# A change to a kernel

A Trainium2 kernel in Tile. Each change is traced through the code before it is run; then its result is given, and at the end why.

## The inputs

From the reference program:

~~~python
D_MODEL = 1024
BATCH = 1
SEQ = 1024
DEPTH = 1
DEC_BATCH = 8
DEC_SEQ = 8
PAST_LEN = 256
PAGE_SIZE = 128
RET_HEADS = 4
RET_DK = 128
RET_DV = 256
RET_QK = RET_HEADS * RET_DK
RET_V = RET_HEADS * RET_DV
RET_CHUNK = 128
ROPE_BASE = 10000.0
POOL_WINDOWS = (2, 4, 8, 16)
POOL_GROUPS = 4
POOL_GDIM = 128
POOL_WIDTH = POOL_GROUPS * POOL_GDIM
POOL_BUF = 15
NSA_HEADS = 8
NSA_KV_HEADS = 2
NSA_GROUP = NSA_HEADS // NSA_KV_HEADS
NSA_DH = 64
NSA_WIDTH = NSA_HEADS * NSA_DH
NSA_KV = NSA_KV_HEADS * NSA_DH
L_CMP = 32
L_SEL = 64
N_SEL = 16
WINDOW = 512
Q_BLOCK = 128
FORCE_SCORE = 1e4
N_BUCKETS = 32
MAX_DIST = 128
EPS = 1e-6
IN_SIZES = (RET_QK, RET_QK, RET_V, RET_V,
            POOL_WIDTH, POOL_WIDTH,
            NSA_WIDTH, NSA_KV, NSA_KV, NSA_KV, NSA_KV, NSA_KV, NSA_KV, 3 * NSA_HEADS, NSA_WIDTH,
            3 * D_MODEL)
D_IN = sum(IN_SIZES)
kernel_name = "hybrid_retention_pool_nsa_decoder_step"
~~~

The reference program's inputs, by name, type and shape:

~~~text
x_prompt: float32 [1, 1024, 1024]
x_sample: float32 [8, 8, 1024]
state_ret: float32 [1, 8, 4, 128, 256]
state_pool: float32 [1, 8, 15, 512]
cache_win: float32 [1, 8, 256, 2, 2, 64]
cache_cmp: float32 [1, 20, 128, 2, 2, 64]
cache_sel: float32 [1, 20, 128, 2, 2, 64]
page_table: int32 [8, 2]
norm_gain: float32 [1, 1024]
w_in: float32 [1, 1024, 8984]
w_pool: float32 [1, 4, 128, 128]
pool_scale: float32 [1, 512]
pe_cmp: float32 [1, 32, 2, 2, 64]
w_ck: float32 [1, 64, 64]
w_cv: float32 [1, 64, 64]
w_br_a: float32 [1, 1024, 1024]
w_br_b: float32 [1, 512, 1024]
w_br_c: float32 [1, 512, 1024]
w_out: float32 [1, 1024, 1024]
rel_bias: float32 [32, 8]
final_gain: float32 [1024]
~~~

## The kernel

This version passes the check below. Parts that the changes do not touch are left out, as marked.

~~~python
# ... lines 1 to 5 stand in the diff
from concourse import mybir
F32 = mybir.dt.float32
F16 = mybir.dt.float16
BF16 = mybir.dt.bfloat16
I32 = mybir.dt.int32
AF = mybir.ActivationFunctionType
ALU = mybir.AluOpType
PSUM = bass.MemoryType.PSUM
DRAM = bass.MemoryType.DRAM
P = 128
# ... lines 16 to 30 left out
C_RET = 0
C_RG = 2048
C_PU = 3072
C_PG = 3584
C_NQ = 4096
C_KV = 4608
C_NG = 5400
C_MG = 5912
# ... lines 39 to 43 left out
def shape_constants():
# ... lines 45 to 80 left out
    c["c_rv"] = rv.astype(f32)
    sm = np.zeros((64, 4), f32)
    sm[js, js // 8 % 4] = 1.0
    c["c_seq"] = sm
    pc = np.zeros((P, 4, 16), np.float64)
    for g, w in enumerate((2, 4, 8, 16)):
# ... lines 87 to 92 stand in the diff
        self.nc = tc.nc
        self.d = d
        self.ctx = ctx
        self.stage = stage
        self.n = 0
        self.post = None
    def nm(self, s):
        self.n += 1
        return f"{s}_{self.n}"
    def pool(self, es, name, bufs=1, space=None, side=None):
        kw = {"reuse_waits": "tile"}
        if space is not None:
            kw["space"] = space
        if side is not None:
            kw["side"] = side
        return es.enter_context(self.tc.tile_pool(name=name, bufs=bufs, **kw))
    def run(self):
        ctx = self.ctx
        right = ExitStack()
        self.setup(ctx)
        with ExitStack() as es:
            self.kvstore(es)
            with ExitStack() as e1:
                self.phase_kv(e1)
            rp = self.pool(right, "gate", side="right")
            self.ga = rp.tile([P, 8, 17, 2, 64], F16, name="ga")
            self.gc = rp.tile([P, 4, 17, 2, 64], F16, name="gc")
# ... lines 120 to 128 stand in the diff
                self.retention(es, self.pool(es, "rps", bufs=1, space=PSUM))
            self.gb = self.pool(right, "gbp", side="right").tile([P, 4, 17, 2, 64], F16, name="gb")
            with ExitStack() as es:
                ps = self.pool(es, "sps", bufs=1, space=PSUM)
                sp = self.pool(es, "smp", bufs=1)
                pool = self.pooling(es, ps)
                next(pool)
                self.sample_attention(sp, ps)
                next(pool, None)
        with ExitStack() as es:
            self.output(es, right)
        if self.post:
            self.post(self)
    def wsplit(self, hi, lo, raw):
        nc = self.nc
        nc.scalar.activation(hi, raw, AF.Copy, scale=WS)
        nc.vector.scalar_tensor_tensor(lo, raw, WS, hi, op0=ALU.mult, op1=ALU.subtract)
    def load_c(self, *srcs):
        nc = self.nc
        raw = self.wp.tile([P, 1024], F32, tag="raw", name=self.nm("raw"), bufs=3)
        o = 0
        for src in srcs:
            n = src.shape[0]
            nc.sync.dma_start(raw[:, o:o + n].rearrange("p (k c) -> p k c", c=P),
                              src.rearrange("(k p) c -> p k c", p=P))
            o += n
        hi = self.wp.tile([P, 8, P], F16, tag="whi", name=self.nm("whi"), bufs=3)
        lo = self.wp.tile([P, 8, P], F16, tag="wlo", name=self.nm("wlo"), bufs=3)
        self.wsplit(hi.rearrange("p k c -> p (k c)"), lo.rearrange("p k c -> p (k c)"), raw)
        return hi, lo
    def load_t(self, pool, cols, tag, bufs, out=None, spare=(), between=None):
        nc = self.nc
        n = sum(x[1] for x in cols)
        hi, lo = out or [pool.tile([P, 8, n], F16, tag=tag + x, name=self.nm(tag + x), bufs=bufs) for x in "hl"]
        w = self.d["w_in"][0]
        for k in range(8):
# ... lines 165 to 169 left out
                raw = self.wp.tile([P, 1024], F32, tag="raw", name=self.nm("raw"), bufs=3)
            o = 0
            for c0, m in cols:
                nc.sync.dma_start(raw[:, o:o + m], w[k * P:(k + 1) * P, c0:c0 + m])
                o += m
            self.wsplit(hi[:, k, :], lo[:, k, :], raw[:, :n])
        return hi, lo
    def proj_t(self, out, hi, lo, t, c0, n):
        nc = self.nc
        m = self.tm(t)
        if t == 8:
            return self.cols2(out, self.xh[:, :, 1024:NTOK], self.xl[:, :, 1024:NTOK], hi, lo, c0, n)
        for k in range(8):
            xh = self.xh[:, k, t * P:t * P + m]
            xl = self.xl[:, k, t * P:t * P + m]
            nc.tensor.matmul(out, xh, hi[:, k, c0:c0 + n], start=(k == 0), stop=False)
            nc.tensor.matmul(out, xh, lo[:, k, c0:c0 + n], start=False, stop=False)
            nc.tensor.matmul(out, xl, hi[:, k, c0:c0 + n], start=False, stop=(k == 7))
    def cols2(self, out, xh, xl, hi, lo, c0, n):
        nc = self.nc
        n2 = n // 2
        for k in range(8):
            for a, b, c in ((xh, hi, 0), (xh, lo, 1), (xl, hi, 2)):
                for s in range(2):
# ... lines 194 to 202 stand in the diff
            nc.tensor.matmul(out, hi[:, k, :], xl, start=False, stop=False)
            nc.tensor.matmul(out, lo[:, k, :], xh, start=False, stop=(k == 7))
    def evac(self, out, c0, ps, n, m):
        nc = self.nc
        if m == P:
            nc.scalar.activation(out[:, c0:c0 + n], ps[:, :n], AF.Copy, scale=IWS)
            return
        for s in range(2):
            nc.scalar.activation(out[:64, c0 + s * (n // 2):c0 + (s + 1) * (n // 2)], ps[s * 64:s * 64 + 64, :n // 2],
# ... lines 212 to 215 left out
    def setup(self, es):
# ... lines 217 to 222 left out
        self.ident = cp.tile([P, P], F32, name="ident")
# ... lines 224 to 229 left out
    def norm_tile(self, xp, ps, gain, t):
# ... lines 231 to 234 left out
        if t == 0:
# ... lines 236 to 238 left out
            nc.sync.dma_start(self.ident, d["c_ident"])
            nc.sync.dma_start(self.a4, d["c_a4"])
            nc.vector.tensor_copy(self.id16, self.ident)
# ... lines 242 to 255 left out
        for q in range(2):
            tp = ps.tile([P, 4, P], F32, tag="tk", name=self.nm("tp"), bufs=2)
            for k in range(4):
                kk = q * 4 + k
                nc.tensor.transpose(tp[:, k, :m], xs[:m, kk * P:(kk + 1) * P], self.ident[:m, :m])
            hi = self.xh[:, q * 4:q * 4 + 4, t * P:t * P + m]
            lo = self.xl[:, q * 4:q * 4 + 4, t * P:t * P + m]
            nc.scalar.copy(hi, tp[:, :, :m])
            nc.vector.tensor_tensor(lo, tp[:, :, :m], hi, op=ALU.subtract)
    def rsqrt(self, out, ss, scale):
        nc = self.nc
        m = out.shape[0]
        nc.vector.tensor_scalar(out, ss, scale, 1e-6, op0=ALU.mult, op1=ALU.add)
        nc.gpsimd.tensor_tensor(out, out, self.half[:m], op=ALU.pow)
    def kvstore(self, es):
# ... lines 271 to 274 left out
        self.vst = ac.tile([P, 8, 2, 2, 2, 64], F16, name="vst")
# ... lines 276 to 293 left out
    def bias_tables(self, bp, ps):
# ... lines 295 to 299 left out
        pt = ps.tile([P, 512], F32, tag="pj", name="btp", bufs=3)
        oh = []
        for s in range(4):
            oh.append(bp.tile([33, 512], F32, tag="oh", name=self.nm("oh"), bufs=4))
# ... lines 304 to 313 left out
        nc.vector.tensor_copy(self.idb, self.ident)
# ... lines 315 to 318 left out
        for c in range(4):
            tr = bp.tile([P, 2, 256], F32, tag="tr", name=self.nm("tr"), bufs=1)
            nc.sync.dma_start(tr, self.bt_ap(Y0 - 127 + 2 * c * NY, [[1, P], [NY, 2], [1, 256]]))
            nc.gpsimd.tensor_copy(self.tnear[:, 2 * c:2 * c + 2], tr[:, :, ::-1])
# ... lines 323 to 349 left out
        ps = self.pool(es, "kps", bufs=1, space=PSUM)
# ... lines 351 to 371 left out
    def cmp_prompt(self, kp, ps, cmt):
# ... lines 373 to 376 left out
        for g in range(2):
# ... lines 378 to 380 left out
            nc.scalar.copy(self.kcst[:, g, 0, :], kc)
            nc.vector.tensor_tensor(self.kcst[:, g, 1, :], kc, self.kcst[:, g, 0, :], op=ALU.subtract)
            vc = ps.tile([P, 64], F32, tag="kc", name=self.nm("vc"), bufs=2)
            nc.tensor.matmul(vc, cmr[gr].rearrange("p a c -> p (a c)"), self.wcvd[gr], start=True, stop=True)
            for r in range(4):
                rr = slice(r * 32, r * 32 + 32)
                nc.scalar.copy(self.vbd[rr, g, 0, r, :], vc[rr])
                nc.vector.tensor_tensor(self.vbd[rr, g, 1, r, :], vc[rr], self.vbd[rr, g, 0, r, :], op=ALU.subtract)
    def kv_tile(self, kp, bp, ps, kh, kl, cmt, t):
# ... lines 390 to 392 left out
        pa = ps.tile([P, 512], F32, tag="pj", name=self.nm("pj"), bufs=3)
        self.proj_t(pa, kh, kl, t, 0, 512)
        self.evac(kvz, 0, pa, 512, m)
        pb = ps.tile([P, 512], F32, tag="pj", name=self.nm("pj"), bufs=3)
# ... lines 397 to 413 left out
        for br in range(2):
# ... lines 415 to 420 left out
            nc.scalar.copy(khi, kin)
            nc.vector.tensor_tensor(klo, kin, khi, op=ALU.subtract)
# ... lines 423 to 433 left out
        if t < 8:
            for br in range(2):
                vin = kvz[:, 384 + 256 * br:512 + 256 * br].rearrange("p (g c) -> p g c", c=64)
                nc.scalar.copy(self.vst[:, t, br, :, 0], vin)
                nc.vector.tensor_tensor(self.vst[:, t, br, :, 1], vin, self.vst[:, t, br, :, 0], op=ALU.subtract)
        else:
            for br in range(2):
# ... lines 441 to 443 left out
                nc.scalar.copy(vt[:, :, 0], vin)
                nc.vector.tensor_tensor(vt[:, :, 1], vin, vt[:, :, 0], op=ALU.subtract)
# ... lines 446 to 471 left out
    def q_tile(self, kp, ps, qh, ql, t):
# ... lines 473 to 475 left out
        pq = ps.tile([P, 512], F32, tag="pj", name=self.nm("pj"), bufs=3)
        self.proj_t(pq, qh, ql, t, 0, 512)
        qs = kp.tile([P, 8, 2, 64], F16, tag="qs", name=self.nm("qs"))
        if t < 8:
            pqv = pq.rearrange("p (h c) -> p h c", c=64)
            nc.scalar.activation(qs[:, :, 0, :], pqv, AF.Copy, scale=IWS)
            nc.vector.scalar_tensor_tensor(qs[:, :, 1, :], pqv, IWS, qs[:, :, 0, :], op0=ALU.mult,
                                           op1=ALU.subtract)
        else:
# ... lines 485 to 487 left out
            nc.scalar.copy(qs[:64], qz[:, :, None, :].to_broadcast([64, 8, 2, 64]))
            qt = kp.tile([P, 8, 2, 64], F16, tag="qs", name=self.nm("qs"))
            nc.vector.tensor_tensor(qt[:64, :, 0, :], qz, qs[:64, :, 0, :], op=ALU.subtract)
# ... lines 491 to 493 left out
        if t < 8:
            nc.scalar.copy(self.qst[:, :, rows], tq)
            return
        for h in range(8):
            nc.tensor.transpose(tq[:64, h, 64:], qt[:64, h, 0], self.id16[:64, :64])
# ... lines 499 to 532 stand in the diff
            for hl in range(2):
                nc.tensor.matmul(s[:, h, :], self.qst[:, h, rows], self.kcst[:, h // 4, hl, :],
                                 start=(hl == 0), stop=(hl == 1))
# ... lines 536 to 541 stand in the diff
        nc.vector.tensor_tensor(sc, sc, st[:, 0, :, None].to_broadcast([P, 8, 32]), op=ALU.subtract)
# ... lines 543 to 554 stand in the diff
            og = o[:, 4 * g:4 * g + 4, :].rearrange("p h c -> p (h c)")
# ... lines 556 to 569 stand in the diff
        w0 = max(0, i - 4) * P
        nw = nk - w0
        near = min(2, i + 1) * P
        far_s, far_w = nk - near, nw - near
        nfs = -(-far_s // 512)
        s = sp.tile([P, 1664], F32, tag="S", name=self.nm("S"), bufs=3)
        st = sp.tile([P, 8], F32, tag="hst", name=self.nm("hst"), bufs=4)
        pn = ps.tile([P, 2, 256], F32, tag="s", name=self.nm("pn"), bufs=3)
        for br in range(2):
            for hl in range(2):
                nc.tensor.matmul(pn[:, br, :near], q, self.kst[:, br * 4 + g * 2 + hl, nk - near:nk],
                                 start=(hl == 0), stop=(hl == 1))
# ... lines 582 to 590 stand in the diff
            for hl in range(2):
                nc.tensor.matmul(pw[:, :far_w], q, self.kst[:, 4 + g * 2 + hl, w0:w0 + far_w],
                                 start=(hl == 0), stop=(hl == 1 and i < 4))
# ... lines 594 to 599 stand in the diff
            for hl in range(2):
                nc.tensor.matmul(pf[:, :n], q, self.kst[:, g * 2 + hl, 512 * c:512 * c + n], start=(hl == 0),
# ... lines 602 to 637 stand in the diff
        nc = self.nc
        gt = self.gate[:, i, 8:24].rearrange("p (b h) -> p b h", h=8)[:, :, 4 * g:4 * g + 4]
        self.norm_gates(l[:, 2], l[:, 0], l[:, 1], gt)
        ob = sp.tile([P, 2, 4, 64], F32, tag="ob", name=self.nm("ob"), bufs=1)
        f = l[:, 2].rearrange("p b h -> p (b h)")[:, :, None].to_broadcast([P, 8, 64])
        nc.vector.tensor_tensor(ob.rearrange("p b h c -> p (b h) c"), o.rearrange("p b h c -> p (b h) c"), f,
                                op=ALU.mult)
        nc.gpsimd.tensor_tensor(ob[:, 0], ob[:, 0], oc[:, 4 * g:4 * g + 4, :], op=ALU.add)
        nc.gpsimd.tensor_tensor(ob[:, 0], ob[:, 0], ob[:, 1], op=ALU.add)
        return ob
    def head_out(self, i, g, ob, sp, ps):
        nc = self.nc
        tp = ps.tile([P, 2, P], F32, tag="tr", name=self.nm("to"), bufs=2)
# ... lines 651 to 656 stand in the diff
        f = dst.rearrange("p j s a c -> p j s (a c)").bitcast(F32)[:, js, cs, :]
        t = pool.tile([P, nj, ncs * 64], F32, tag="gtmp", name=self.nm("gtmp"))
        f = f.rearrange("p j s c -> p j (s c)")
        if isinstance(src, list):
            for a in range(nj):
                for q in range(2):
# ... lines 663 to 668 left out
        tv = t.rearrange("p j (s c) -> p j s c", c=64)
        nc.scalar.copy(dst[:, js, cs, 0, :], tv)
        nc.gpsimd.tensor_tensor(dst[:, js, cs, 1, :], tv, dst[:, js, cs, 0, :], op=ALU.subtract)
    def gcf(self):
        return self.gc.rearrange("p j s a c -> p j s (a c)").bitcast(F32)
    def gaf(self):
# ... lines 675 to 685 stand in the diff
                nc.scalar.copy(u[:, :n], pj[:, :n])
# ... lines 687 to 692 stand in the diff
        pt = d["page_table"]
        nc.sync.dma_start(ptab, bass.AP(tensor=pt.tensor, offset=pt.offset, ap=[[0, P], [1, 16]]))
        idx = sc.tile([P, 16], I32, name="idx")
        self.sidx = idx
        nc.gpsimd.iota(idx, pattern=[[0, 16]], base=0, channel_multiplier=1)
        nc.vector.scalar_tensor_tensor(idx, ptab, 128, idx, op0=ALU.mult, op1=ALU.add)
        yield
        self.tcs = tcs = sc.tile([P, 256], F32, name="tcs")
        self.tnw = tnw = sc.tile([P, 4, 64], F32, name="tnw")
        self.tcc = tcc = sc.tile([P, 4, 64], F32, name="tcc")
        nc.vector.memset(tnw, NEG)
        nc.vector.memset(tcc, NEG)
        tr = rp.tile([P, 272], F32, name="sbr", bufs=1)
        with nc.allow_non_contiguous_dma(reason="bias rows by head and token"):
            for b in range(2):
                pr = slice(b * 64, b * 64 + 64)
                nc.sync.dma_start(tr[pr, 0:256], self.bt_ap(Y0 + 1, [[NY, 8], [1, 8], [1, 256]]))
                nc.sync.dma_start(tr[pr, 256:264], self.bt_ap(Y0 - 7, [[NY, 8], [1, 8], [1, 8]]))
                for h in range(8):
                    pr2 = slice(b * 64 + h * 8, b * 64 + h * 8 + 8)
                    nc.sync.dma_start(tr[pr2, 264:272], self.bt_ap(Y0 + 1 + h * NY, [[1, 8], [32, 8]]))
                yield
        nc.vector.tensor_copy(tcs, tr[:, 0:256][:, ::-1])
        for b in range(2):
            pr = slice(b * 64, b * 64 + 64)
            for tt in range(4):
                c0 = (2 * tt + b) * 8
                nc.vector.tensor_copy(tnw[pr, tt, c0:c0 + 8], tr[pr, 256:264][:, ::-1])
                nc.vector.tensor_copy(tcc[pr, tt, c0:c0 + 8], tr[pr, 264:272][:, ::-1])
            yield
        cmts = rp.tile([P, 2, 64], F32, name="cmts", bufs=1)
        raws = {}
        for c in range(18):
# ... lines 726 to 736 left out
            yield
        self.kcs = kcs = sc.tile([P, 2, 64], F16, name="kcs")
        kch = sc.tile([P, 2, 64], F16, name="kch")
        self.vcs = vcs = sc.tile([64, 2, 2, 64], F16, name="vcs")
        for g in range(2):
# ... lines 742 to 744 left out
            nc.scalar.copy(kch[:, g], kc)
            nc.vector.tensor_copy(kcs[:64, g], kch[:64, g])
            nc.vector.tensor_tensor(kcs[64:, g], kc[64:], kch[64:, g], op=ALU.subtract)
            vc = ps.tile([64, 64], F32, tag="sa", name=self.nm("vc"), bufs=2)
            nc.tensor.matmul(vc, cmts[gr, 1, :], self.wcvd[gr], start=True, stop=True)
            nc.scalar.copy(vcs[:, g, 0, :], vc)
            nc.vector.tensor_tensor(vcs[:, g, 1, :], vc, vcs[:, g, 0, :], op=ALU.subtract)
            yield
# ... lines 753 to 756 left out
    def sample_attention(self, sp, ps):
# ... lines 758 to 762 left out
        for tt in range(4):
            raws = []
            for b in range(2):
# ... lines 766 to 770 left out
                raws.append(raw)
            vs = sp.tile([P, 2, 2, 2, 2, 2, 64], F16, tag="svs", name=self.nm("svs"))
            ks = sp.tile([P, 2, 2, 2, 256], F16, tag="sks", name=self.nm("sks"))
            for b in range(2):
                kd = sp.tile([P, 4, 2, 2, 64], F16, tag="skd", name=self.nm("skd"))
                vo = vs[:, b].rearrange("p q r g a c -> p (q r) g a c")
                for c0, o in ((0, kd), (128, vo)):
                    x = raws[b][:, :, :, c0:c0 + 128].rearrange("p q r (g c) -> p (q r) g c", c=64)
                    nc.scalar.copy(o[:, :, :, 0], x)
                    nc.vector.tensor_tensor(o[:, :, :, 1], x, o[:, :, :, 0], op=ALU.subtract)
# ... lines 781 to 784 left out
                o = ks[:, b].rearrange("p r g k -> p (r g k)")
                i = tk.rearrange("p a k -> p (a k)")
                if b:
                    nc.scalar.copy(o, i)
# ... lines 789 to 792 left out
            for br in range(3):
                for a, kr in ((0, slice(0, P)), (1, slice(0, 64))):
                    fl = dict(start=(a == 0), stop=(a == 1))
                    for b in range(2):
                        for g in range(2):
                            r = slice(32 * (2 * b + g), 32 * (2 * b + g) + 32)
                            q = self.qsts[kr, a, 2 * tt + b, 4 * g:4 * g + 4, :].rearrange("p h t -> p (h t)")
                            tp = (0, r.start)
                            if br < 2:
                                nc.tensor.matmul(s1[r, br, :], q, ks[kr, b, br, g], tile_position=tp, **fl)
                            kn = self.kns[kr, br * 2 + g] if br < 2 else kcs[kr, g]
                            nc.tensor.matmul(s2[r, br, :], q, kn, tile_position=tp, **fl)
# ... lines 805 to 826 left out
            ta = ps.tile([P, 4, P], F32, tag="st", name=self.nm("ta"), bufs=1)
            for c in range(4):
                nc.tensor.transpose(ta[:, c, :], s[:, c * P:(c + 1) * P], self.ident)
            tb = ps.tile([P, 2, P], F32, tag="st", name=self.nm("tb"), bufs=1)
            nc.tensor.transpose(tb[:, 0, :], s[:, 512:640], self.ident)
            nc.tensor.transpose(tb[:64, 1, :], s[:, 640:704], self.ident)
            ph = sp.tile([P, 6, P], F16, tag="sph", name=self.nm("sph"))
            pl = sp.tile([P, 6, P], F16, tag="spl", name=self.nm("spl"))
            for dst, src in ((slice(0, 4), ta), (slice(4, 5), tb[:, 0:1])):
                nc.scalar.copy(ph[:, dst], src)
                nc.vector.tensor_tensor(pl[:, dst], src, ph[:, dst], op=ALU.subtract)
            nc.scalar.copy(ph[:64, 5], tb[:64, 1])
            nc.vector.tensor_tensor(pl[:64, 5], tb[:64, 1], ph[:64, 5], op=ALU.subtract)
            o = ps.tile([P, 2, 64], F32, tag="sb", name=self.nm("so"), bufs=2)
            for b in range(2):
                for g in range(2):
                    r = slice(32 * (2 * b + g), 32 * (2 * b + g) + 32)
                    tp = (0, r.start)
                    rhs = [vs[:, b, c % 2, c // 2, g] for c in range(4)] + [self.vns[:, g], vcs[:, g]]
                    for c in range(6):
                        k = 64 if c == 5 else P
                        nc.tensor.matmul(o[r].rearrange("p a c -> p (a c)"), ph[:k, c, r],
                                         rhs[c].rearrange("p a c -> p (a c)"), start=(c == 0), stop=False,
                                         tile_position=tp)
                        nc.tensor.matmul(o[r, 0, :], pl[:k, c, r], rhs[c][:, 0, :], start=False, stop=(c == 5),
                                         tile_position=tp)
            oc = sp.tile([P, 2, 64], F32, tag="soc", name=self.nm("soc"))
            nc.vector.tensor_reduce(oc[:, 0, :], o.rearrange("p a c -> p c a"), axis=mybir.AxisListType.X, op=ALU.add)
            nc.vector.tensor_copy(oc[:, 1, :], oc[:, 0, :])
            to = ps.tile([P, 2, 8, 8], F32, tag="st", name=self.nm("sto"), bufs=1)
            nc.tensor.transpose(to.rearrange("p b h t -> p (b h t)"), oc.rearrange("p a c -> p (a c)"), self.ident)
            for b in range(2):
                c0 = (2 * tt + b) * 8
                for par in range(2):
                    pr = slice(par * 64, par * 64 + 64)
                    nc.vector.scalar_tensor_tensor(gt[pr, :, c0:c0 + 8], to[pr, b, par:8:2, :], 1.0 / 128,
                                                   self.gcf()[pr, :, 16, c0:c0 + 8], op0=ALU.mult, op1=ALU.mult)
        nc.scalar.copy(self.gc[:, :, 16, 0, :], gt)
        nc.vector.tensor_tensor(self.gc[:, :, 16, 1, :], gt, self.gc[:, :, 16, 0, :], op=ALU.subtract)
    def retention(self, es, ps):
# ... lines 867 to 892 left out
        load = lambda h: self.load_t(rw, [(C_RET + h * P, P), (512 + h * P, P), (1024 + h * 256, 256)], "rw", 2)
        w = {0: load(0)}
        steps = [(h, t) for h in range(4) for t in (0, 1, 2, 3, 8, 4, 5, 6, 7)]
        prep = self.sample_prep(rp, ps)
        live = []
        for n in range(len(steps) + NSTAGE):
            z = None
            if n < len(steps):
                h, t = steps[n]
                z = ps.tile([P, 512], F32, tag="pj", name=self.nm("z"), bufs=2)
                self.proj_t(z, *w[h], t, 0, 512)
                if t == 2 and h < 3:
                    w[h + 1] = load(h + 1)
            for x in reversed(live):
                next(x, None)
            if z is not None:
                live.append(self.ret_tile(rp, ps, h, t, z, env))
            if n:
                next(prep, None)
        self.early_gates(rp, ps)
        self.wpu = self.load_c(self.d["w_in"][0][:, C_PU:C_PU + P])
    def early_gates(self, sp, ps):
        nc = self.nc
        self.egd = self.dr.tile([N_EARLY, P, NTOK], F32, name="egd")
        for e in range(N_EARLY):
            hi, lo = self.load_c(self.d["w_in"][0][:, C_MG + e * P:C_MG + (e + 1) * P])
            for s0, n in KSEG:
                pj = ps.tile([P, 512], F32, tag="pj", name=self.nm("eg"), bufs=2)
                self.proj_c(pj[:, :n], hi, lo, s0, n)
                th = sp.tile([P, 384], F32, tag="th", name=self.nm("th"), bufs=1)
                nc.scalar.activation(th[:, :n], pj[:, :n], AF.Tanh, scale=1.0 / 128)
                nc.sync.dma_start(self.egd[e, :, s0:s0 + n], th[:, :n])
    def ret_tile(self, rp, ps, h, t, z, env):
# ... lines 926 to 940 left out
        if t < 8:
            nc.scalar.activation(vh, z[:, 256:], AF.Copy, scale=IWS)
            nc.vector.scalar_tensor_tensor(vl, z[:, 256:], IWS, vh, op0=ALU.mult, op1=ALU.subtract)
        else:
            v32 = rp.tile([64, 256], F32, tag="v32", name=self.nm("v32"), bufs=1)
            nc.scalar.activation(v32, z[64:, :256], AF.Copy, scale=IWS)
            nc.scalar.copy(vh[:64], v32)
            nc.vector.tensor_tensor(vl[:64], v32, vh[:64], op=ALU.subtract)
        tp = ps.tile([P, 2, P], F32, tag="tr", name=self.nm("rtp"), bufs=2)
        for a in range(2):
            nc.tensor.transpose(tp[:, a, :m], rot[:m, a], self.ident[:m, :m])
        qh = rp.tile([P, 2, P], F16, tag="qh", name=self.nm("qh"), bufs=3)
        ql = rp.tile([P, 2, P], F16, tag="ql", name=self.nm("ql"), bufs=3)
        nc.scalar.copy(qh[:, :, :m], tp[:, :, :m])
        nc.vector.tensor_tensor(ql[:, :, :m], tp[:, :, :m], qh[:, :, :m], op=ALU.subtract)
        kh = rp.tile([P, P], F16, tag="kh", name=self.nm("kh"), bufs=3)
        kl = rp.tile([P, P], F16, tag="kl", name=self.nm("kl"), bufs=3)
        s0 = [self.ret_load(rp, h, c) for c in range(4)] if t == 8 else None
        tail = rv[:m, k, 1, h:h + 1]
        nc.scalar.activation(kh[:m], rot[:m, 1], AF.Copy, scale=tail)
        nc.vector.scalar_tensor_tensor(kl[:m], rot[:m, 1], tail, kh[:m], op0=ALU.mult, op1=ALU.subtract)
        yield
        at = ps.tile([P, P], F32, tag="sa", name=self.nm("at"), bufs=2)
        self.mm3(at[:m, :m], (qh[:, 1, :m], ql[:, 1, :m]), (qh[:, 0, :m], ql[:, 0, :m]), True, True)
# ... lines 965 to 967 left out
        if t < 8:
            ah = rp.tile([P, P], F16, tag="ah", name=self.nm("ah"))
            al = rp.tile([P, P], F16, tag="al", name=self.nm("al"))
            nc.scalar.copy(ah, am)
            nc.vector.tensor_tensor(al, am, ah, op=ALU.subtract)
        else:
            ah, al = amp[:, 0], amp[:, 1]
            av = am[:64, :64].rearrange("p (f j t) -> p j f t", j=4, t=8)
            nc.scalar.copy(self.padded(ah), av)
            nc.vector.tensor_tensor(self.padded(al), av, self.padded(ah), op=ALU.subtract)
        sp = [self.ret_split(rp, x) for x in s0[:2]] if t == 8 else None
        yield
# ... lines 980 to 983 left out
        self.mm3(o, (ah, al), (vh[:m], vl[:m]), True, t == 0)
        if t < 8:
            if t:
                self.mm3(o, (qh[:, 0, :], ql[:, 0, :]), state[1:], False, True)
            self.rstate = self.ret_state(rp, ps, h, t, state, (kh, kl), (vh, vl), float(np.exp(128 * lg[h])))
        else:
            self.ret_sample(rp, ps, h, o, qm, qh, ql, (kh, kl), (vh, vl), seq16, float(np.exp(8 * lg[h])), s0, sp)
        st = rp.tile([P, 4], F32, tag="rst", name=self.nm("rst"), bufs=4)
        ob = rp.tile([P, 256], F32, tag="ob", name=self.nm("ob"), bufs=3)
        nc.scalar.activation(ob, o, AF.Square, accum_out=st[:, 0:1])
        nc.scalar.copy(ob, o)
# ... lines 995 to 997 left out
        yield
        self.ret_out(rp, ps, h, t, ob, st)
# ... lines 1000 to 1002 left out
    def ret_out(self, rp, ps, h, t, ob, st):
        nc = self.nc
        nc.vector.tensor_scalar(ob, ob, st[:, 2:3], None, op0=ALU.mult)
        to = ps.tile([P, 2, P], F32, tag="tr", name=self.nm("rto"), bufs=2)
        for a in range(2):
            nc.tensor.transpose(to[:, a], ob[:, a * P:(a + 1) * P], self.ident)
# ... lines 1009 to 1013 left out
    def mm3(self, out, lhs, rhs, start, stop):
        nc = self.nc
        nc.tensor.matmul(out, lhs[0], rhs[0], start=start, stop=False)
        nc.tensor.matmul(out, lhs[0], rhs[1], start=False, stop=False)
        nc.tensor.matmul(out, lhs[1], rhs[0], start=False, stop=stop)
    def ret_state(self, rp, ps, h, t, state, k, v, gd):
        nc = self.nc
        pu = ps.tile([P, 256], F32, tag="sb", name=self.nm("ru"), bufs=2)
        self.mm3(pu, k, v, True, True)
        s = rp.tile([P, 256], F32, tag="S", name=self.nm("S"))
        if state is None:
# ... lines 1025 to 1032 left out
        nc.scalar.copy(sh, s)
        nc.vector.tensor_tensor(sl, s, sh, op=ALU.subtract)
        return s, sh, sl
    def ret_load(self, rp, h, c):
        x = rp.tile([P, 2, 256], F32, tag="s0", name=self.nm("s0"), bufs=4)
        self.nc.sync.dma_start(x, self.d["state_ret"][0, 2 * c:2 * c + 2, h].rearrange("b k e -> k b e"))
        return x
    def ret_split(self, rp, x):
        xh = rp.tile([P, 2, 256], F16, tag="s0h", name=self.nm("s0h"))
        xl = rp.tile([P, 2, 256], F16, tag="s0l", name=self.nm("s0l"))
        self.nc.scalar.copy(xh, x)
        self.nc.vector.tensor_tensor(xl, x, xh, op=ALU.subtract)
        return xh, xl
    def ret_sample(self, rp, ps, h, o, qm, qh, ql, k, v, seq16, g8, states, split):
# ... lines 1047 to 1051 left out
        for f in range(2):
# ... lines 1053 to 1055 left out
            for i, (a, b) in enumerate(((0, 0), (1, 0), (0, 1))):
# ... lines 1057 to 1059 left out
                nc.scalar.copy(vm[ri], v[b][r])
            s0 = states[2 * f:2 * f + 2]
            pairs = split if f == 0 else [self.ret_split(rp, x) for x in s0]
# ... lines 1063 to 1067 left out
            for c in range(2):
                b0 = 4 * f + 2 * c
# ... lines 1070 to 1072 left out
                nc.vector.scalar_tensor_tensor(s0[c], s0[c], g8, pu, op0=ALU.mult, op1=ALU.add)
                nc.gpsimd.dma_start(d["o_ret_s"][0, b0:b0 + 2, h].rearrange("b k e -> k b e"), s0[c])
    def pooling(self, es, ps):
# ... lines 1076 to 1091 left out
        for q in range(5):
            if q < 4:
                dds[q] = self.pool_sums(q, wp, ps, pcnt, sb, op, os_)
            if q == 0:
                yield
# ... lines 1097 to 1100 left out
    def pool_sums(self, g, wp, ps, pcnt, sb, op, os_):
        nc, d = self.nc, self.d
        w = 2 << g
        hi, lo = self.load_c(d["w_in"][0][:, C_PU + g * P:C_PU + g * P + P]) if g else self.wpu
# ... lines 1105 to 1107 left out
        for s0, n in KSEG:
            pj = ps.tile([P, 512], F32, tag="pj", name=self.nm("pj"), bufs=2)
            self.proj_c(pj[:, :n], hi, lo, s0, n)
            m = min(n, 1024 - s0)
            nc.scalar.activation(ue[:, 16 + s0:16 + s0 + m], pj[:, :m], AF.Copy, scale=IWS)
            if m < n:
                nc.scalar.activation(us[:, :, 15:23], pj[:, m:n].rearrange("p (b t) -> p b t", t=8), AF.Copy,
                                     scale=IWS)
        tb = ps.tile([P, P], F32, tag="pl", name=self.nm("ptb"), bufs=1)
        nc.tensor.transpose(tb[:, :120], sb[:, g * P:(g + 1) * P], self.ident[:120, :120])
# ... lines 1118 to 1121 left out
        t1 = ps.tile([P, P], F32, tag="pl", name=self.nm("pt1"), bufs=1)
        nc.tensor.transpose(t1[:120], tl[:, :120], self.ident)
        nc.vector.tensor_copy(os_[:, g * P:(g + 1) * P], t1[:120])
        t2 = ps.tile([P, P], F32, tag="pl", name=self.nm("pt2"), bufs=1)
        nc.tensor.transpose(t2[:15], tl[:, 120:135], self.ident)
        nc.vector.tensor_copy(op[:, g * P:(g + 1) * P], t2[:15])
        cur, curs, sh = ue, us, 1
        while sh < w:
# ... lines 1130 to 1136 left out
        nc.vector.scalar_tensor_tensor(dd[:, 16:1024], cur[:, 32:1040], 1.0 / w, ue[:, 32:1040],
                                       op0=ALU.mult, op1=ALU.subtract)
        nc.vector.tensor_tensor(dd[:, 0:16], cur[:, 16:32], pcnt[:, g], op=ALU.mult)
        nc.vector.tensor_tensor(dd[:, 0:16], dd[:, 0:16], ue[:, 16:32], op=ALU.subtract)
        nc.vector.scalar_tensor_tensor(dd[:, 1024:].rearrange("p (b t) -> p b t", t=8), curs[:, :, 15:23], 1.0 / w,
                                       us[:, :, 15:23], op0=ALU.mult, op1=ALU.subtract)
        return dd
    def pool_gate(self, g, wp, ps, wpl, psc, dd):
        nc, d = self.nc, self.d
        hi, lo = self.load_c(d["w_in"][0][:, C_PG + g * P:C_PG + g * P + P])
        for s0, n in KSEG:
            pj = ps.tile([P, 512], F32, tag="pj", name=self.nm("pj"), bufs=2)
            self.proj_c(pj[:, :n], hi, lo, s0, n)
            th = wp.tile([P, 384], F32, tag="th", name=self.nm("th"), bufs=1)
            nc.scalar.activation(th[:, :n], pj[:, :n], AF.Tanh, scale=1.0 / 128)
            nc.vector.scalar_tensor_tensor(th[:, :n], th[:, :n], 1.0, pj[:, :n], op0=ALU.add, op1=ALU.mult)
            y = ps.tile([P, 384], F32, tag="pl", name=self.nm("y"), bufs=1)
            nc.tensor.matmul(y[:, :n], wpl[:, g], dd[:, s0:s0 + n], start=True, stop=True)
            nc.vector.scalar_tensor_tensor(th[:, :n], y[:, :n], psc[:, g:g + 1], th[:, :n],
                                           op0=ALU.mult, op1=ALU.mult)
            cs = slice(s0 // 64, (s0 + n) // 64)
            tv = th[:, :n].rearrange("p (s c) -> p s c", c=64)
            nc.scalar.copy(self.gb[:, g, cs, 0, :], tv)
            nc.vector.tensor_tensor(self.gb[:, g, cs, 1, :], tv, self.gb[:, g, cs, 0, :], op=ALU.subtract)
    def output(self, es, right):
        nc, d = self.nc, self.d
        mp = self.pool(es, "mrg")
        ps = self.pool(es, "ops", bufs=1, space=PSUM)
# ... lines 1165 to 1168 left out
        w = d["w_in"][0]
        with ExitStack() as e:
            wk = self.pool(e, "mwk", bufs=2)
            for j in range(8):
# ... lines 1173 to 1175 left out
                for br in range(3):
                    early = br == 0 and j < N_EARLY
                    if not early:
                        gh, gl = self.load_c(w[:, C_MG + br * 1024 + j * P:C_MG + br * 1024 + (j + 1) * P])
                    if br == 0:
                        wb = self.load_c(d["w_br_a"][0][:, cj])
                        src, ks = self.ga, range(0, 8)
                    elif br == 1:
                        wb = self.load_c(d["w_br_b"][0][:, cj], d["w_br_c"][0][:, cj])
                        src, ks = self.gb, range(0, 4)
                    else:
                        src, ks = self.gc, range(4, 8)
                    for si, (s0, n) in enumerate(KSEG):
                        sg = wk.tile([P, 384], F32, tag="sg", name=self.nm("sg"))
                        if early:
                            nc.sync.dma_start(sg[:, :n], self.egd[j, :, s0:s0 + n])
# ... lines 1192 to 1213 left out
            raw = self.wp.tile([P, 1024], F32, tag="raw", name=self.nm("raw"), bufs=3)
# ... lines 1215 to 1280 left out
    for name, shape in OUTS:
# ... lines 1282 to 1287 left out
~~~

## The check

Each version is built for the chip and then run in the instruction-level simulator with its race detector on. The run must end, and the outputs must be finite and agree with the reference within bounds. A version can fail by a data race, a semaphore race, a deadlock, NaN or inf, wrong values, a read of memory that it has not written, or a refusal by the build. The simulator fills memory that was never written with NaN and refuses most reads of bytes that still belong to an earlier tile. Tile gives a tile its slot at its first write; tiles of one tag take their slots in the order in which the code first writes them, while other ready work may be reordered; a deadlock over slots is found when the kernel is built.

## Change 1, to the kernel above

~~~diff
--- before.py
+++ after.py
@@ -1,5 +1,7 @@
 import math
+from collections import deque
 from contextlib import ExitStack
+from functools import partial
 import numpy as np
 import concourse.bass as bass
 import concourse.tile as tile
@@ -87,6 +89,26 @@
         pc[:, g, :] = 1.0 / np.minimum(np.arange(16) + 1, w)
     c["c_pcnt"] = pc.astype(f32)
     return c
+class Plan:
+    LAT = 0.25
+    def __init__(self):
+        self.free = {"pe": 0.0, "act": 0.0, "dve": 0.0}
+        self.slots = {}
+    def run(self, eng, ready, cost):
+        self.free[eng] = max(self.free[eng], ready + self.LAT) + cost
+        return self.free[eng]
+    def pe(self, columns):
+        self.free["pe"] += columns / 2400
+        return self.free["pe"]
+    def act(self, ready, n):
+        return self.run("act", ready, 0.1 + n * 0.00083)
+    def dve(self, ready, n):
+        return self.run("dve", ready, 0.07 + n * 0.00104)
+    def hold(self, tag, bufs, until):
+        self.slots.setdefault(tag, deque([0.0] * bufs)).append(until)
+        self.slots[tag].popleft()
+    def slot(self, tag):
+        return self.slots[tag][0] + self.LAT if tag in self.slots else 0.0
 class Kern:
     def __init__(self, ctx, tc, d, stage=99):
         self.tc = tc
@@ -120,9 +142,10 @@
             with ExitStack() as e1:
                 sp = self.pool(e1, "attw", bufs=2)
                 ps = self.pool(e1, "aps", bufs=1, space=PSUM)
-                self.silu_c(sp, self.gcf(), C_NG, 4, ps)
-                self.prompt_attention(sp, ps)
-                self.silu_c(sp, self.gaf(), C_RG, 8, ps)
+                for _ in self.silu_c(sp, self.gcf(), C_NG, 4, ps):
+                    pass
+                with self.tc.manual_schedule(engines={mybir.EngineType.PE}):
+                    self.prompt_attention(sp, ps, self.silu_c(sp, self.gaf(), C_RG, 8, ps))
         with ExitStack() as eo:
             self.smc = self.pool(eo, "smc")
             with ExitStack() as es:
@@ -194,9 +217,9 @@
                     cs = slice(c0 + s * n2, c0 + s * n2 + n2)
                     nc.tensor.matmul(out[s * 64:s * 64 + 64, :n2], a[:, k, :], b[:, k, cs],
                                      start=(k == 0 and c == 0), stop=(k == 7 and c == 2), tile_position=(0, s * 64))
-    def proj_c(self, out, hi, lo, s0, n):
-        nc = self.nc
-        for k in range(8):
+    def proj_c(self, out, hi, lo, s0, n, ks=range(8)):
+        nc = self.nc
+        for k in ks:
             xh = self.xh[:, k, s0:s0 + n]
             xl = self.xl[:, k, s0:s0 + n]
             nc.tensor.matmul(out, hi[:, k, :], xh, start=(k == 0), stop=False)
@@ -499,34 +522,42 @@
         for a, r in ((0, P), (1, 64)):
             nc.scalar.copy(self.qsts[:r, a].rearrange("p b h t -> p h b t"),
                            tq[:r, :, a * 64:a * 64 + 64].rearrange("p h (b t) -> p h b t", t=8))
-    def prompt_attention(self, sp, ps):
-        nc = self.nc
-        prev = out = None
-        for i in range(8):
-            for g in range(2):
-                for r in range(4):
-                    sc = self.head_scores(i, g, r, sp, ps)
-                    if prev:
-                        out = self.head_step(prev, out, sp, ps)
-                    if g == 0 and r == 0:
-                        oc = self.cmp_attention(i, sp, ps)
-                    prev = (i, g, r, sc, oc)
-        out = self.head_step(prev, out, sp, ps)
-        self.head_out(*out, sp, ps)
-    def head_step(self, prev, out, sp, ps):
-        i, g, r, sc, oc = prev
-        if r == 0:
-            self.o = ps.tile([P, 2, 4, 64], F32, tag="o", name=self.nm("o"))
-            self.l = sp.tile([P, 3, 2, 4], F32, tag="l", name=self.nm("l"), bufs=3)
-        self.head_values(i, g, r, sc, self.o, self.l, sp, ps)
-        if r == 1 and out:
-            self.head_out(*out, sp, ps)
-            out = None
-        if r == 3:
-            out = (i, g, self.head_norm(i, g, self.o, self.l, oc, sp))
-        return out
+    def prompt_attention(self, sp, ps, fill):
+        plan = self.plan = Plan()
+        heads = [(i, g, r) for i in range(8) for g in range(2) for r in range(4)]
+        self.todo_t, self.todo_v, self.todo_x = deque(), deque(), deque()
+        self.o_free, self.oc = 0.0, {}
+        self.done = 0
+        nxt, scores = 0, None
+        while True:
+            now = plan.free["pe"]
+            if scores is None and nxt < len(heads) and nxt < self.done + 3:
+                scores = self.head_scores(*heads[nxt], sp, ps)
+                nxt += 1
+            wait = []
+            for q in (self.todo_v, self.todo_t, self.todo_x):
+                if q:
+                    t = max(q[0][0], plan.slot(q[0][1]))
+                    if t <= now:
+                        q.popleft()[2]()
+                        break
+                    wait.append(t)
+            else:
+                if scores is not None:
+                    if plan.slot("s") <= now:
+                        if next(scores, 0) == 0:
+                            scores = None
+                        continue
+                    wait.append(plan.slot("s"))
+                n = next(fill, None)
+                if n is not None:
+                    plan.pe(n)
+                elif wait:
+                    plan.free["pe"] = min(wait)
+                elif nxt == len(heads):
+                    break
     def cmp_attention(self, i, sp, ps):
-        nc = self.nc
+        nc, plan = self.nc, self.plan
         rows = slice(i * P, i * P + P)
         s = ps.tile([P, 8, 32], F32, tag="s", name=self.nm("sc"), bufs=3)
         for h in range(8):
@@ -536,6 +567,8 @@
         sc = sp.tile([P, 8, 32], F32, tag="sc", name=self.nm("sc"))
         r0 = 28 - 4 * i
         nc.vector.tensor_tensor(sc, s, self.tcmp[:, :, r0:r0 + 32], op=ALU.add)
+        d = plan.dve(plan.pe(512), 256)
+        plan.hold("s", 3, d)
         st = sp.tile([P, 4, 8], F32, tag="st", name=self.nm("st"))
         nc.vector.tensor_reduce(st[:, 0], sc, axis=mybir.AxisListType.X, op=ALU.max)
         nc.vector.tensor_scalar(st[:, 0], st[:, 0], CLAMP, None, op0=ALU.max)
@@ -543,12 +576,22 @@
         nc.scalar.activation(sc, sc, AF.Exp, bias=self.lnb, scale=0.125)
         nc.vector.tensor_reduce(st[:, 1], sc, axis=mybir.AxisListType.X, op=ALU.add)
         self.norm_gates(st[:, 3], st[:, 1], st[:, 2], self.gate[:, i, 0:8])
+        a = plan.act(plan.dve(d, 600), 256)
+        plan.dve(a, 400)
+        self.todo_x.append((a, "tr", partial(self.cmp_values, i, sc, st, sp, ps)))
+    def cmp_values(self, i, sc, st, sp, ps):
+        nc, plan = self.nc, self.plan
         tp = ps.tile([P, 2, P], F32, tag="tr", name=self.nm("tp"), bufs=2)
         for g in range(2):
             nc.tensor.transpose(tp[:, g, :], sc[:, 4 * g:4 * g + 4, :].rearrange("p h c -> p (h c)"), self.ident)
         pc = sp.tile([P, 2, 2, P], F16, tag="pc", name=self.nm("pc"))
         nc.scalar.copy(pc[:, 0], tp)
         nc.vector.tensor_tensor(pc[:, 1], tp, pc[:, 0], op=ALU.subtract)
+        d = plan.dve(plan.act(plan.pe(512), 256), 256)
+        plan.hold("tr", 2, d)
+        self.todo_x.append((d, "tr", partial(self.cmp_out, i, pc, st, sp, ps)))
+    def cmp_out(self, i, pc, st, sp, ps):
+        nc, plan = self.nc, self.plan
         o = ps.tile([P, 8, 64], F32, tag="tr", name=self.nm("oc"), bufs=2)
         for g in range(2):
             vb = self.vbd[:, g].rearrange("p a h c -> p a (h c)")
@@ -556,14 +599,15 @@
             self.mm3(og, (pc[:, 0, g], pc[:, 1, g]), (vb[:, 0], vb[:, 1]), True, True)
         oc = sp.tile([P, 8, 64], F32, tag="oc", name=self.nm("oc"), bufs=1)
         nc.vector.tensor_tensor(oc, o, st[:, 3, :, None].to_broadcast([P, 8, 64]), op=ALU.mult)
-        return oc
+        plan.hold("tr", 2, plan.dve(plan.pe(1536), 512))
+        self.oc[i] = oc
     def norm_gates(self, out, l, tmp, gate):
         nc = self.nc
         nc.vector.tensor_scalar(tmp, l, LMIN, None, op0=ALU.max)
         nc.vector.reciprocal(tmp, tmp)
         nc.vector.tensor_tensor(out, tmp, gate, op=ALU.mult)
     def head_scores(self, i, g, r, sp, ps):
-        nc = self.nc
+        nc, plan = self.nc, self.plan
         h = 4 * g + r
         q = self.qst[:, h, i * P:i * P + P]
         nk = (i + 1) * P
@@ -582,9 +626,13 @@
         tn = self.tnear[:, h, 256 - near:256]
         outs = (s[:, nk - near:nk], s[:, nk + nw - near:nk + nw])
         mcol = [0 if nfs == 0 else 2, 1 if far_w == 0 else 3]
+        e = plan.pe(4 * near)
         for br in range(2):
             nc.vector.tensor_tensor_reduce(out=outs[br], in0=pn[:, br, :near], in1=tn, scale=1.0, scalar=LOW,
                                            op0=ALU.add, op1=ALU.max, accum_out=st[:, mcol[br]:mcol[br] + 1])
+            d = plan.dve(e, near)
+        plan.hold("s", 3, d)
+        yield 1
         cf = self.cfar[:, h:h + 1]
         if far_w:
             pw = ps.tile([P, 512], F32, tag="s", name=self.nm("pw"), bufs=3)
@@ -594,6 +642,8 @@
             if i >= 4:
                 nc.tensor.matmul(pw[:, :P], self.idb, self.wmask, start=False, stop=True)
             self.far(s[:, nk:nk + far_w], pw[:, :far_w], cf, st[:, 3:4], st[:, 1:2])
+            plan.hold("s", 3, plan.dve(plan.pe(2 * far_w + (P if i >= 4 else 0)), far_w))
+            yield 1
         for c in range(nfs):
             n = min(512, far_s - 512 * c)
             pf = ps.tile([P, 512], F32, tag="s", name=self.nm("pf"), bufs=3)
@@ -602,36 +652,58 @@
                                  stop=(hl == 1))
             src, dst = (2, 4)[c], 0 if c == nfs - 1 else 4
             self.far(s[:, 512 * c:512 * c + n], pf[:, :n], cf, st[:, src:src + 1], st[:, dst:dst + 1])
+            plan.hold("s", 3, plan.dve(plan.pe(2 * n), n))
+            if c < nfs - 1:
+                yield 1
         nm = sp.tile([P, 2], F32, tag="nm", name=self.nm("nm"), bufs=4)
         nc.vector.tensor_scalar(nm, st[:, 0:2], -0.125, LN_PS, op0=ALU.mult, op1=ALU.add)
-        return s, nm
-    def head_values(self, i, g, r, sc, o, l, sp, ps):
-        nc = self.nc
-        s, nm = sc
-        nk = (i + 1) * P
-        w0 = max(0, i - 4) * P
-        nw = nk - w0
+        d = plan.dve(plan.free["dve"], 0)
+        if r == 0:
+            self.l = sp.tile([P, 3, 2, 4], F32, tag="l", name=self.nm("l"), bufs=4)
+        l = self.l
         segs = (s[:, 0:nk], s[:, nk:nk + nw])
+        ends = []
         for br in range(2):
             nc.scalar.activation(segs[br], segs[br], AF.Exp, bias=nm[:, br:br + 1], scale=0.125,
                                  accum_out=l[:, 0, br, r:r + 1])
+            ends.append(plan.act(d, segs[br].shape[1] + 100))
         kbs = [(0, kb) for kb in range(i + 1)] + [(1, w0 // P + kb) for kb in range(nw // P)]
-        nb = len(kbs)
-        for b0 in range(0, nb, 4):
-            n = min(4, nb - b0)
-            tp = ps.tile([P, 4, P], F32, tag="tr", name=self.nm("tp"), bufs=2)
-            for b in range(n):
-                nc.tensor.transpose(tp[:, b, :], s[:, (b0 + b) * P:(b0 + b + 1) * P], self.ident)
-            ph = sp.tile([P, 4, P], F16, tag="ph", name=self.nm("ph"), bufs=3)
-            pl = sp.tile([P, 4, P], F16, tag="pl", name=self.nm("pl"), bufs=3)
-            nc.scalar.copy(ph[:, :n], tp[:, :n])
-            nc.vector.tensor_tensor(pl[:, :n], tp[:, :n], ph[:, :n], op=ALU.subtract)
-            for b in range(n):
-                br, kb = kbs[b0 + b]
-                first = b0 + b in (0, i + 1)
-                last = b0 + b in (i, nb - 1)
-                v = self.vst[:, kb, br, g]
-                self.mm3(o[:, br, r, :], (ph[:, b, :], pl[:, b, :]), (v[:, 0], v[:, 1]), first, last)
+        for b0 in range(0, len(kbs), 4):
+            e = ends[kbs[min(b0 + 3, len(kbs) - 1)][0]]
+            self.todo_t.append((e, "tr", partial(self.head_turn, i, g, r, s, l, kbs, b0, sp, ps)))
+        if g == 0 and r == 0:
+            self.todo_x.append((0.0, "s", partial(self.cmp_attention, i, sp, ps)))
+    def head_turn(self, i, g, r, s, l, kbs, b0, sp, ps):
+        nc, plan = self.nc, self.plan
+        n = min(4, len(kbs) - b0)
+        tp = ps.tile([P, 4, P], F32, tag="tr", name=self.nm("tp"), bufs=2)
+        for b in range(n):
+            nc.tensor.transpose(tp[:, b, :], s[:, (b0 + b) * P:(b0 + b + 1) * P], self.ident)
+        ph = sp.tile([P, 4, P], F16, tag="ph", name=self.nm("ph"), bufs=3)
+        pl = sp.tile([P, 4, P], F16, tag="pl", name=self.nm("pl"), bufs=3)
+        nc.scalar.copy(ph[:, :n], tp[:, :n])
+        nc.vector.tensor_tensor(pl[:, :n], tp[:, :n], ph[:, :n], op=ALU.subtract)
+        d = plan.dve(plan.act(plan.pe(n * 256), n * P), n * P)
+        plan.hold("tr", 2, d)
+        if b0 + n == len(kbs):
+            self.done += 1
+        t = max(d, self.o_free) if r == 0 and b0 == 0 else d
+        self.todo_v.append((t, None, partial(self.head_mix, i, g, r, l, kbs, b0, n, ph, pl, sp, ps)))
+    def head_mix(self, i, g, r, l, kbs, b0, n, ph, pl, sp, ps):
+        if r == 0 and b0 == 0:
+            self.o = ps.tile([P, 2, 4, 64], F32, tag="o", name=self.nm("o"))
+        for b in range(n):
+            br, kb = kbs[b0 + b]
+            v = self.vst[:, kb, br, g]
+            self.mm3(self.o[:, br, r, :], (ph[:, b, :], pl[:, b, :]), (v[:, 0], v[:, 1]),
+                     b0 + b in (0, i + 1), b0 + b in (i, len(kbs) - 1))
+        e = self.plan.pe(n * 204)
+        if r == 3 and b0 + n == len(kbs):
+            while i not in self.oc:
+                self.todo_x.popleft()[2]()
+            ob = self.head_norm(i, g, self.o, l, self.oc[i], sp)
+            self.o_free = self.plan.dve(e, 800)
+            self.todo_x.append((self.o_free + 1.5, "tr", partial(self.head_out, i, g, ob, sp, ps)))
     def far(self, out, in_, cf, m_in, m_out):
         self.nc.vector.tensor_scalar(out, in_, cf, m_in, op0=ALU.add, op1=ALU.max, accum_out=m_out)
     def head_norm(self, i, g, o, l, oc, sp):
@@ -651,6 +723,8 @@
         for jj in range(2):
             nc.tensor.transpose(tp[:, jj, :], ob[:, 0, 2 * jj:2 * jj + 2, :].rearrange("p h c -> p (h c)"), self.ident)
         self.gated(self.gc, slice(2 * g, 2 * g + 2), slice(2 * i, 2 * i + 2), tp, sp)
+        self.plan.hold("tr", 2, self.plan.dve(self.plan.pe(512), 256))
+        self.plan.act(self.plan.free["dve"], 256)
     def gated(self, dst, js, cs, src, pool):
         nc = self.nc
         nj, ncs = js.stop - js.start, cs.stop - cs.start
@@ -675,11 +749,18 @@
         return self.ga.rearrange("p j s a c -> p j s (a c)").bitcast(F32)
     def silu_c(self, sp, dst, c0, nj, ps):
         nc = self.nc
+        load = lambda j: self.load_c(self.d["w_in"][0][:, c0 + j * P:c0 + j * P + P])
+        nxt = load(0)
         for j in range(nj):
-            hi, lo = self.load_c(self.d["w_in"][0][:, c0 + j * P:c0 + j * P + P])
+            hi, lo = nxt
+            if j < nj - 1:
+                nxt = load(j + 1)
             for s0, n in KSEG:
                 pj = ps.tile([P, 512], F32, tag="pj", name=self.nm("pj"), bufs=2)
-                self.proj_c(pj[:, :n], hi, lo, s0, n)
+                for k in range(8):
+                    self.proj_c(pj[:, :n], hi, lo, s0, n, range(k, k + 1))
+                    if k < 7:
+                        yield 3 * n
                 th = sp.tile([P, 384], F32, tag="th", name=self.nm("th"), bufs=1)
                 nc.scalar.activation(th[:, :n], pj[:, :n], AF.Tanh, scale=1.0 / 128)
                 u = sp.tile([P, 384], F32, tag="tu", name=self.nm("tu"), bufs=1)
@@ -687,6 +768,7 @@
                 o = dst[:, j, s0 // 64:(s0 + n) // 64, :].rearrange("p s c -> p (s c)")
                 nc.gpsimd.tensor_tensor(o, th[:, :n], u[:, :n], op=ALU.mult)
                 nc.gpsimd.tensor_tensor(o, o, u[:, :n], op=ALU.add)
+                yield 3 * n
     def sample_prep(self, rp, ps):
         nc, d, sc = self.nc, self.d, self.smc
         ptab = rp.tile([P, 16], I32, name="ptab", bufs=1)
~~~

### Trace

1. Hunks in order:
 - Imports: `deque`, `partial`.
 - `Plan`: a build-time clock for PE, ACT and DVE, plus slot times per tag.
 - `run`: the first `silu_c` is drained; attention and the second run under `manual_schedule(engines={PE})`.
 - `proj_c`: gains `ks`.
 - `prompt_attention`: queues `todo_v`, `todo_t`, `todo_x` and a filler.
 - `cmp_attention`: split in three (tags `s`, `tr`, `sc`, `st`, `pc`, `oc`).
 - `head_scores`: a generator, holding the Exps and `l` (now bufs=4).
 - `head_turn`, `head_mix`: replace `head_values` (tags `tr`, `ph`, `pl`, `o`).
 - `head_out`: plan bookkeeping.
 - `silu_c`: yields inside a `pj` accumulation and loads one weight ahead.

2. Imports and names. `partial` and `deque` are imported before use. `self.plan` is set at the top of `prompt_attention`, before any consumer. The first `silu_c` never touches `plan`. `ends` and `kbs` use `nk`, `nw`, `w0`, `i`, all live in the generator.

3. PSUM space. Tags are `s` 3 banks, `tr` 2, `pj` 2, `o` 1 (2*4*64*4 = 2048 bytes): 8 of 8, with no new tag. `l` grows by 96 bytes per partition.

4. Can the interleaved `pj` groups clear each other's bits? The Trainium skill states that a first matmul clears one bank over the written quadrants. `pj`, `s`, `tr` and `o` are separate tiles in separate banks, and `silu_c` has one open `pj`. In `proj_c`, `start=(k == 0)` and `stop=(k == 7)` remain right for `range(k, k + 1)`. In `o`, mixes come FIFO from `todo_v`, so each (br, r) group is finished before the next opens.

5. `silu_c` weights: `nxt = load(j + 1)` keeps two `whi`/`wlo` pairs live against bufs=3. Pair j+3 is written after pair j's last matmul in code order.

6. `S`, bufs=3: `nxt < self.done + 3` and `self.done += 1` after a head's last transposes. Head 3 starts only once head 0's reads of `S` are written in the code. That guard holds.

7. `ph`/`pl`, bufs=3: turn n needs `plan.slot("tr")`, that is d(n-2) + 0.25 <= now. The mix of turn n-2 became ready at d(n-2), and `todo_v` is tested first. So at most two turns await mixes, and bufs=3 suffices. The `o_free` term never exceeds d, since the DVE clock is monotone.

8. `oc`, bufs=1: might `cmp_out` of i+1 come before `head_norm(i, 1)`? `cmp_values` becomes ready at an ACT time later than the Exps of heads already scored, and turns and mixes go first. The norm of (i, 1) therefore precedes it. If `oc` is missing, `while i not in self.oc` forces the chain.

9. `ob`, bufs=1: `head_norm` writes it, and `head_out` reads it by PE transposes. Formerly `head_out` ran at r == 1 of the next group, by construction. Now it is the entry `(self.o_free + 1.5, "tr", partial(self.head_out, ...))` in `todo_x`, the last queue tested. Does anything make it run before the next `head_norm`? The only forcing is the `while` on `oc`, which is idle for g = 1 because `oc[i]` already exists. So timing in `Plan` must decide.

10. When can a `tr` entry of `todo_x` run? Its slot test is the one used for `todo_t`. So it runs only if a `tr` slot is free while the front turn's Exp time e has not arrived, or `todo_t` is empty. Steady state for i = 0: one turn of n = 2 per head.
 - Score n is planned straight after turn n-3 releases the limit.
 - Its DVE work follows d(n-3): two of about 0.20, then 0.25 + 0.07, then ACT 0.25 + 0.29 + 0.29. So e(n) is about d(n-3) + 1.55.
 - The next turn's copy is queued on the ACT clock behind those Exps: 0.31, then 0.25 + 0.34 on DVE. So d(n-2) is about d(n-3) + 2.45.
 - Turn n can take its slot at d(n-2) + 0.25, about d(n-3) + 2.7. By then e(n) is already past.
 Hence, whenever a slot frees, the front turn is ready and takes it, and `todo_x` gets none.

11. Is that peculiar to i = 0? For i = 1 (n = 4), e(n) is about d(n-3) + 2.05 and d(n-2) about d(n-3) + 3.4: the same ordering. For i = 7 there are 13 blocks and 4 turns per head, so even more turns pass between scoring head k+2 and its first turn. Filler chunks (3*384/2400 = 0.48) only move `now` forward, and `todo_t` is still tested before `todo_x`. The startup is different: `cmp_values(0)` can slip in while heads 1 and 2 await their Exps, and otherwise it is forced.

12. Consequence, followed for group (0,0). Its `head_norm` writes `ob` #1 and queues `head_out(0,0)`. Four turns and mixes of (0,1) pass. `head_norm(0,1)` is then written with `head_out(0,0)` still queued: its DVE multiply reads `o` #2 and first-writes `ob` #2, which needs `ob` #1 released. That release needs the transposes in `head_out(0,0)`. Next on PE comes the mix of (1,0,0), first-writing `o` #3 with bufs=1, which needs the multiply to have read `o` #2. PE is manually ordered, so the transposes, written later, stay behind this blocked matmul. The forced drain in the last mix of (1,0,3) is also too late. The cycle: mix -> `o` -> multiply -> `ob` -> `head_out` transposes -> mix.

13. Could freedom on other engines break it? DVE and GpSimd may reorder, but every edge of the cycle is a slot, data or fixed-PE edge. Only a `head_out` slipping in early would avoid it, and that depends on the approximate clock.

14. Weighing: spaces, accumulation groups, `S`, `ph` and `oc` close. The one open risk is `ob` with a starved `todo_x`. Steps 10 and 11 say starvation is the normal regime, so a slot deadlock found while building is forecast. Doubt remains from the startup transients and the hand-run clock.

Verdict before the run: it deadlocks (chance of passing: 35 in 100).

### Result

The version deadlocked.

~~~text
DeadlockException: Deadlock detected!
Tile whi_384_2952 (needed by I-2954, InstActivation from kernel.py::167) is waiting for a slot of tag 'whi' of pool 'wpipe' (bufs=3); all of that tag's slots are held by whi_219_2118, whi_283_2402, whi_345_2696.
Tile raw_573_3935 (needed by I-3936, InstDMACopy from kernel.py::175) is waiting for a slot of tag 'raw' of pool 'wpipe' (bufs=3); all of that tag's slots are held by raw_383_2950, raw_450_3296, raw_510_3605.
Tile ob_322_2592 (needed by I-2593, InstTensorTensor from kernel.py::715) is waiting for a slot of tag 'ob' of pool 'attw' (bufs=1); all of that tag's slots are held by ob_288_2428.
Tile o_334_2641 (needed by I-2642, InstMatmult from kernel.py::1098) is waiting for a slot of tag 'o' of pool 'aps' (bufs=1); all of that tag's slots are held by o_289_2441.
If the tiles on a line above must be live at the same time, raise bufs= for their tag or give some of them another tag.
  line 1365, in kernel: with tile.TileContext(nc) as tc:
~~~

## Trying a fix

Steps 9 to 12 already found this fault. `ob_322`, the second `head_norm`, waits for `ob_288`, whose `head_out` is still queued; `o_334` waits for `o_289`, which that norm must read, and stops PE. The `whi` and `raw` lines are likely followers. A repair must write every pending `head_out` before the next `head_norm`.

~~~diff
--- before.py
+++ after.py
@@ -700,5 +700,5 @@
         e = self.plan.pe(n * 204)
         if r == 3 and b0 + n == len(kbs):
-            while i not in self.oc:
+            while i not in self.oc or any(x[2].func == self.head_out for x in self.todo_x):
                 self.todo_x.popleft()[2]()
             ob = self.head_norm(i, g, self.o, l, self.oc[i], sp)
~~~

The transposes that release the old `ob` now precede the next norm and the next `o` matmul in PE order, whatever the plan's clock says. For g = 1 the drain stops at `head_out(i, 0)`, queued before `cmp_attention(i + 1)`, so it does not pull in a later `oc`. No space is added. Forced entries take `tr` slots whose readers need only earlier PE work. What remains is an `oc` or filler fault hidden behind the first, which weighs little. Chance of passing: 83 in 100.

The patched version passed the check.

The run confirms that the order of `head_out` and the next `head_norm` was the fault; the patched version was not run on a chip. The repair need not be as strict as the try says: with `ob` at bufs=1 and PE in manual order, the transposes of `head_out` must stand on PE before the first matmul into the `o` that waits for the next `head_norm`. Writing them before that norm is one way to ensure this. The patch cures the fault and keeps the queues. It gives up the plan's freedom to put `head_out` off past the next norm, and forced entries skip the time and slot tests. That the drain stops ahead of a later `cmp_attention` rests on step 7's clock bound, which no run tested alone.

## Why change 1 failed

With `ob` at bufs=1 and PE in manual order, the last reader of one `ob`, the transposes in `head_out`, must be written ahead of every PE instruction that waits for the next `head_norm`, which needs that slot. The first of these is the first matmul into the next `o`; writing the transposes before that norm is enough. The rule comes from the slot count and the fixed PE order in the code. Before the change the call of `head_out` at r == 1 of the next group in `head_step` kept it by construction.

On a chip. The build stops while the instructions are being ordered, so no program exists and nothing reaches a chip.

The trace in hindsight. Steps 9 and 12 decided it: for g = 1 no line forces `head_out` before the next `head_norm`, or before the `o` matmul that waits for it, and the cycle runs through `o`, `ob` and the PE order. Step 12 placed the block at group (0,1). Steps 10 and 11 rest on a hand-run clock with rounded sums, an estimate that no run confirms in detail; step 11's "the same ordering" for i = 1 was not worked through for every queue. The first result settles step 14's doubt, whether the clock would let each `head_out` in early: it did not. The pass of the patched version bears out that `ob` was the one open risk for the check. The trace did not foresee the `whi` and `raw` lines; step 5 looked at code order only.

To carry over. When a change turns a fixed call order into queues driven by an estimated clock while an engine's order is manual, check for each tag that some line keeps the last reader of a tile out from behind any instruction, in the manual order, that waits for the tile due to take its slot. With bufs=1 that is the next tile of the tag.
